# A change to a kernel

A Trainium2 kernel in raw Bass. Each change is traced through the code before it is run; then its result is given, and at the end why.

## The inputs

From the reference program:

~~~python
D_MODEL = 1024
BATCH = 1
SEQ = 256
DEPTH = 1
MOBA_HEADS = 8
MOBA_HEAD_DIM = 64
MOBA_BLOCK = 256
MOBA_TOPK = 3
MOBA_Q_CHUNK = 64
RG_WIDTH = D_MODEL
RG_BLOCKS = 16
RG_BLOCK_DIM = RG_WIDTH // RG_BLOCKS
RG_CONV = 4
RG_C = 8.0
RG_A_MIN = 0.9
RG_A_MAX = 0.999
DIFF_HEADS = 4
DIFF_HEAD_DIM = 64
DIFF_Q_BLOCK = 128
D_FF = 2816
FFN_CONV = 3
N_BRANCHES = 3
RMS_EPS = 1e-6
MOBA_WIDTH = MOBA_HEADS * MOBA_HEAD_DIM
DIFF_QK_WIDTH = DIFF_HEADS * 2 * DIFF_HEAD_DIM
DIFF_V_WIDTH = DIFF_HEADS * 2 * DIFF_HEAD_DIM
IN_WIDTHS = (MOBA_WIDTH, MOBA_WIDTH, MOBA_WIDTH, DIFF_QK_WIDTH, DIFF_QK_WIDTH, DIFF_V_WIDTH, RG_WIDTH, RG_WIDTH, N_BRANCHES * D_MODEL)
IN_COLS = sum(IN_WIDTHS)
_first_inputs = first_inputs
_narrow_inputs = first_inputs
DEPTH_2 = 2
POOL_WINDOWS = (2, 4, 8, 16)
N_POOL_GROUPS = 4
POOL_GROUP_DIM = D_MODEL // 16
POOL_WIDTH = N_POOL_GROUPS * POOL_GROUP_DIM
HEAD_DIM = 64
N_Q_HEADS = D_MODEL // 128
N_KV_HEADS = 2
GROUP = N_Q_HEADS // N_KV_HEADS
def setup_inputs(seed=0):
    out = dict(first_inputs(seed))
    for name, value in second_inputs(seed + 1).items():
        if name != "x":
            out[name + "_2"] = value
    return out
def setup_inputs(seed=0):
    import zlib
    import numpy as np
    out = dict(_drawn_inputs(seed))
    spreads = {}
    factors = {'pool_scale_2': 3.643, 'attn_sinks_2': 8.0}
    for name, (base, spread) in spreads.items():
        noise = np.random.default_rng([zlib.crc32(name.encode()), seed]).standard_normal(out[name].shape)
        drawn = base * np.exp(spread * noise) if base else spread * noise
        out[name] = jnp.asarray(drawn.astype(out[name].dtype))
    for name, factor in factors.items():
        out[name] = (out[name] * factor).astype(out[name].dtype)
    return out
~~~

## The kernel

This version passes the check below. Parts that the changes do not touch are left out, as marked.

~~~python
import math
from contextlib import ExitStack
import numpy as np
import concourse.bass as bass
from concourse import mybir
P = 128
S = 256
DM = 1024
KT = DM // P
HD = 64
FF = 2816
FT = FF // P
# ... lines 13 to 15 left out
MOBA_H, DIFF_H = 8, 4
ALPHA = (2 * LAYERS2) ** 0.25
RMS_EPS, LN_EPS = 1e-6, 1e-5
LAM_INIT = 0.8 - 0.6 * math.exp(-0.3 * 0)
# ... lines 20 to 27 stand in the diff
    def phase(name, array, tiles, parts):
        start[name] = len(units)
        for t in range(tiles):
            at = 0
            for n in parts:
                units.append((array, t, at, n))
                at += n
    phase("win1", "w_win1", WIN1, (8,))
    phase("merge1", "w_merge1", KT, (8, 8))
    phase("wout1", "w_out1", KT, (8,))
# ... lines 38 to 45 stand in the diff
    return units, start
UNITS, START = unit_table()
FFNS = ("1", "20", "21")
COLS = {}
def _columns():
    at = 0
# ... lines 52 to 86 left out
def schedule():
    slots = {}
    def at(n, *step):
        slots.setdefault(n, []).append(step)
# ... lines 91 to 116 left out
    for l in range(LAYERS2):
# ... lines 118 to 120 left out
        for i in range(4):
            at(b + 4 + i, "rope", l, 1 + i)
        for j in range(8):
            g = 16 + 8 * l + j
            at(b + 9 + 2 * j, "scores", g)
            at(b + 11 + 2 * j, "weights", MOBA_H + DIFF_H + 8 * l + j)
            at(b + 12 + 2 * j, "values", MOBA_H + DIFF_H + 8 * l + j)
# ... lines 128 to 134 stand in the diff
        at(b + 1 + i, name)
    order = ("rg_split", "rg_scan", "turn_v", "turn_v2", "rope", "weights", "scores", "values")
    for steps in slots.values():
        steps.sort(key=lambda s: order.index(s[0]) if s[0] in order else len(order))
    return slots
SLOTS = schedule()
def build(nc, args, out):
# ... lines 142 to 144 left out
    with ctx:
        def sb(name, shape, dt=f32, stack=ctx):
            return stack.enter_context(nc.sbuf_tensor(name, shape, dt))
# ... lines 148 to 153 left out
        xhi = sb("xhi", [P, KT, S], r32)
        xlo = sb("xlo", [P, KT, S], r32)
        yhi = sb("yhi", [P, 16, S], r32)
        ylo = sb("ylo", [P, 16, S], r32)
# ... lines 158 to 177 left out
        with ExitStack() as two:
            u2 = sb("u2", [P, 44, S], stack=two)
# ... lines 180 to 187 left out
        pads = sb("pads", [P, 4, 2, 16 + S])
# ... lines 189 to 215 left out
        unit_done = sem("unit_done")
        ones_set = sem("ones_set")
        dve_chain, act_chain, pool_chain = sem("dve_chain"), sem("act_chain"), sem("pool_chain")
        scored, logits, expd, weighted, turned, turn_read, valued, out_hi, out_read = (
# ... lines 220 to 237 left out
        branch_read, merged, m_hi, m_lo = sem("branch_read"), sem("merged"), sem("m_hi"), sem("m_lo")
        diff_sq, diff_sum, diff_root, diff_y, diff_hi, diff_lo = (
            sem(n) for n in ("diff_sq", "diff_sum", "diff_root", "diff_y", "diff_hi", "diff_lo"))
        copied = sem("copied")
        angles, sines, roped, lam_exp, prep = sem("angles"), sem("sines"), sem("roped"), sem("lam_exp"), sem("prep")
        pooled, pool_y, pool_hi, pool_lo = sem("pooled"), sem("pool_y"), sem("pool_hi"), sem("pool_lo")
        gconv, gconv_hi, gconv_lo = sem("gconv"), sem("gconv_hi"), sem("gconv_lo")
        stored = sem("stored")
        block = ctx.enter_context(nc.Block())
        def wait(eng, s, base, it=0, per=0):
            if isinstance(it, int):
                if base + it * per > 0:
                    eng.wait_ge(s, base + it * per)
            else:
                eng.wait_ge(s, it * per + base)
        def repeat(eng, name, count, per, body, peel_first=False):
            rounds = count // per
            lo, hi = (1 if peel_first else 0), rounds - 1
# ... lines 256 to 282 left out
        def tile(ten, t, it=0, per=0):
# ... lines 284 to 294 left out
        FREE, RESULT, counts = [], {}, {}
        def results(name, n, s):
            RESULT.setdefault(name, len(FREE))
            for _ in range(n):
                counts[s.name] = counts.get(s.name, 0) + 1
                FREE.append((s, counts[s.name]))
        results("win1", 24, copied)
        results("win1", KT, conv_done)
        results("win1", 4 * KT, copied)
        results("merge1", MERGE1, branch_read)
        results("wout1", KT, res_new)
# ... lines 306 to 313 stand in the diff
        def bank_of(r):
            return unit_bank[r % 3]
        def down_bank(name, t):
            return unit_bank[(RESULT[name] + t % 2) % 3]
        def copies_before(l):
            return 7 * KT + WIN2 * l
        BRANCH_BASE = {0: 0, KT: MERGE1, 2 * KT: MERGE1 + MERGE2}
        def branch_bank(r, which, t):
            return unit_bank[r % 3][:, which * S:(which + 1) * S] if which < 2 else (ps_stat, ps_misc)[t % 2][:, S:2 * S]
        def branch_part(base, t, branch):
            if branch == 0:
                return merged_tile(base, t)
# ... lines 326 to 331 stand in the diff
        XHI = {n: KT * i for i, n in enumerate(NORMS)}
        SUM = {n: i + 1 for i, n in enumerate(NORMS)}
        SQ = {"mix": 0, "ffn": KT // 2, "final": KT // 2 + KT}
        FIRST_SUMMED = KT - 2
        ACCQ = {n: FIRST_SUMMED - 1 + (KT - 2) * (i - 1) if i else 0 for i, n in enumerate(NORMS)}
# ... lines 337 to 356 left out
        def _(sp):
            for i in range(KT // 2):
                sp.dma_start(x[:, 2 * i:2 * i + 2, :], args["x"][:, 2 * i:2 * i + 2, :]).then_inc(load_x[i], 16)
            def load(n, it=0, per=0):
                array, t, first, blocks = UNITS[n]
                wait(sp, split_lo, n - RING + 1, it, per)
                tiles = per // len(DOWN_PARTS) if array.startswith("w_down") else per
                src = args[array][t:t + 1] if isinstance(it, int) else args[array][bass.ds(it * tiles + t, 1)]
                sp.dma_start(raw[:, n % RING, 0:blocks * P], src[:, :, first * P:(first + blocks) * P].rearrange(
                    "o p n -> (o p) n")).then_inc(arrived[n % RING], 16)
            def loads(name, count, per):
                repeat(sp, name, count, per, lambda n, i, it: load(n, it, per))
# ... lines 369 to 376 left out
            sp.dma_start(poolw[:], args["pool_w"]).then_inc(load_rg, 16)
            for n in range(RING, WIN1 + MERGE1):
                load(n)
            loads("wout1", KT, 3)
# ... lines 381 to 389 stand in the diff
            for t in range(KT):
                sp.wait_ge(*NORMED["ln21", t])
                sp.dma_start(out[:, t, :], x[:, t, :]).then_inc(stored, 16)
            sp.wait_ge(stored, 16 * KT)
        @block.gpsimd
        def _(pool):
            count = [0]
            def link(ins):
                count[0] += 1
                ins.then_inc(pool_chain, 1)
# ... lines 400 to 409 left out
            def step_pool_sums(l):
                link(pool.memset(pads[:, :, :, 0:16], 0.0))
                pool.wait_ge(copied, copies_before(l) + 8)
# ... lines 413 to 418 left out
                for g, (src, t) in enumerate(((pads[0:64, 1, 0, 16:16 + S], 0), (pads[64:128, 2, 0, 16:16 + S], 0),
                                              (pads[0:64, 3, 1, 16:16 + S], 1), (s16, 1))):
                    lo = 64 * (g % 2)
                    rc = const[lo:lo + 64, CONST["count"] + t * S:CONST["count"] + (t + 1) * S]
                    dst = u2[lo:lo + 64, 39 + t, :]
                    link(pool.tensor_tensor(dst, src, rc, ALU.mult))
                pool.tensor_tensor(u2[:, 39:41, :], u2[:, 39:41, :], pads[:, 0, :, 16:16 + S], ALU.subtract).then_inc(pooled, 1)
            def step_rg_input(t):
# ... lines 427 to 432 left out
                pool.tensor_scalar(u1[:, QA + t, :], u1[:, KC + t, :], 2.0, -1.0, ALU.mult, ALU.add).then_inc(rg_driven, 1)
# ... lines 434 to 438 left out
            def steps(n):
                for name, *a in SLOTS.get(n, []):
                    if name in STEPS:
                        STEPS[name](*a)
# ... lines 443 to 459 left out
            def merge(base, units):
                for t in range(KT):
                    m = merged_tile(base, t)
                    for branch in (2, 1):
                        done = units * t + (1 if units == 2 and branch == 2 else units)
                        pool.wait_ge(branch_read, BRANCH_BASE[base] + done)
                        ins = pool.tensor_tensor(m, m, branch_part(base, t, branch), ALU.add)
                        if branch == 1:
                            ins.then_inc(merged, 1)
                        else:
                            link(ins)
            def add_tile(t, sums, one, other, done, base):
                if t == 1:
                    pool.tensor_tensor(acc[:, sums, :], other, one, ALU.add).then_inc(done, 1)
                elif t > 1:
                    pool.wait_ge(done, base + t - 1)
                    pool.tensor_tensor(acc[:, sums, :], acc[:, sums, :], one, ALU.add).then_inc(done, 1)
            def low_parts(which, src):
                for t in POOL_LOW:
                    pool.wait_ge(*NORMED[which, t])
                    pool.wait_ge(x_hi, XHI[which] + t + 1)
                    pool.tensor_tensor(xlo[:, t, :], src[:, t, :], xhi[:, t, :].bitcast(f32), ALU.subtract).then_inc(x_lo_pool, 1)
# ... lines 482 to 488 left out
            def layer_norm(which):
# ... lines 490 to 497 left out
                for t in range(1, KT):
                    if t == KT - 1:
                        pool.wait_ge(dev_squared, KT * (i + 1))
                    pool.tensor_tensor(dev[:, t, :], dev[:, t, :], mean_rows, ALU.add).then_inc(recentred, 1)
            def keep(which):
                for t in range(KT):
                    pool.wait_ge(scaled, KT * LNI[which] + t + 1)
                    pool.tensor_scalar(x[:, t, :], dev[:, t, :], col(which[:3] + "_b" + which[3], t), None, ALU.add).then_inc(x_kept, 1)
            add_squares("mix")
            low_parts("mix", dev)
            for n in range(WIN1):
                steps(n)
            merge(0, 2)
            add_squares("ffn")
            low_parts("ffn", dev)
            ffn(0, "up1")
# ... lines 514 to 520 stand in the diff
                keep(f"ln1{l}")
                ffn(1 + l, f"up2{l}")
                layer_norm(f"ln2{l}")
                if l < LAYERS2 - 1:
                    keep(f"ln2{l}")
        @block.scalar
        def _(act):
            def hi_part(n, it=0, per=0):
                if n >= len(UNITS):
                    return
                blocks = UNITS[n][3]
                wait(act, arrived[n % RING], 16 * (n // RING + 1), it, 16 * per // RING)
                wait(act, unit_done, n - RING + 1, it, per)
                act.activation(whi[:, n % RING, 0:blocks * P], raw[:, n % RING, 0:blocks * P], ACT.Copy).then_inc(split_hi, 1)
            def norm_root(which, eps):
                if which in LNI:
                    act.wait_ge(var_ready, LNI[which] + 1)
                    src, scale = statistic(VAR), 1.0
                else:
                    act.wait_ge(summed, SUM[which])
                    src, scale = square_sums, 1.0 / DM
                act.activation(statistic(DEVIATION), src, ACT.Sqrt, scale=scale, bias=eps_col(eps)).then_inc(rooted, 1)
                if which in LNI:
                    act.wait_ge(mean_spread, LNI[which] + 1)
                    act.activation(mean_rows, spread_mean, ACT.Copy).then_inc(mean_copied, 1)
# ... lines 546 to 559 left out
            def norm_hi(which, src, after={}):
                for t in range(KT):
# ... lines 562 to 564 left out
                    act.activation(xhi[:, t, :], src[:, t, :], ACT.Copy).then_inc(x_hi, 1)
# ... lines 566 to 574 left out
            def step_prepare_sines():
                act.wait_ge(angles, 1)
                act.activation(rope_cs[:, 1, :], tmp[:, 0, :], ACT.Sin).then_inc(sines, 1)
                act.activation(rope_cs[:, 0, :], tmp[:, 0, :], ACT.Sin, scale=0.5).then_inc(sines, 1)
                act.wait_ge(prep, 2)
                act.activation(small[:, SP2:SP2 + KT], small[:, SP2:SP2 + KT], ACT.Exp, scale=-1.0).then_inc(lam_exp, 1)
                act.activation(small[:, LAMS + 2:LAMS + 4], small[:, LAMS:LAMS + 2], ACT.Exp).then_inc(lam_exp, 1)
            def step_turn_v(which, half):
                u = MISC[("turn_v", which, half)]
                act.wait_ge(misc_done, u + 1)
                act.activation((va, vc)[which][:, half, :], ps_misc[:], ACT.Copy).then_inc(misc_read, 1)
            def step_turn_v2(l):
                u = MISC[("turn_v2", l)]
                act.wait_ge(misc_done, u + 1)
                act.activation(u2[:, VT2, :], ps_misc[:, 0:S], ACT.Copy).then_inc(misc_read, 1)
# ... lines 590 to 600 left out
            def step_weights(w):
                act.wait_ge(turned, w + 1)
                wait(act, valued, w - 1)
                act.activation(probT[:, w % 2, :], ps_turn[:, 0:3 * P], ACT.Copy).then_inc(turn_read, 1)
            def step_values(w):
# ... lines 606 to 608 left out
                if w < 8:
                    act.activation(yhi[:, w // 2, :], ps_out[:, 0:S], ACT.Copy).then_inc(out_hi, 1)
                elif w < 12:
                    h = w - 8
                    act.activation(u1[:, KC + h, :], ps_out[:, 0:S], ACT.Square).then_inc(diff_sq, 1)
                    act.activation(u1[:, QC + h, :], ps_out[:, 0:S], ACT.Copy).then_inc(out_read, 1)
                else:
                    act.activation(yhi[:, 2 + ((w - 12) % 8) // 2, :], ps_out[:, 0:S], ACT.Copy).then_inc(out_hi, 1)
# ... lines 617 to 624 left out
            def step_diff_norm():
                for h in range(DIFF_H):
                    act.wait_ge(diff_y, h + 1)
                    act.activation(yhi[:, 12 + h, :], u1[:, QC + h, :], ACT.Copy).then_inc(diff_hi, 1)
            def step_rg_gates(t):
# ... lines 630 to 632 left out
                act.activation(tmp[:, t % 2, :], ps_misc[:, 0:S], ACT.Tanh, scale=0.5, bias=small[:, HBA + t:HBA + t + 1]).then_inc(rg_tanh, 1)
                act.activation(tmp[:, 2 + t % 2, :], ps_misc[:, S:2 * S], ACT.Tanh, scale=0.5, bias=small[:, HBX + t:HBX + t + 1]).then_inc(misc_read, 1)
# ... lines 635 to 637 left out
            def step_rg_gelu():
                act.wait_ge(copied, 4 * KT)
# ... lines 640 to 644 left out
            def step_rg_split(t):
                act.wait_ge(rg_hidden, t + 1)
                act.activation(yhi[:, 4 + t, :], u1[:, XR + t, :], ACT.Copy).then_inc(rg_hi, 1)
            def step_pool_mix(l):
                act.wait_ge(misc_done, MISC[("pool_mix", l)] + 1)
                for t in range(2):
                    act.activation(u2[:, 39 + t, :], ps_misc[:, t * S:(t + 1) * S], ACT.Copy, scale=col(f"pool_scale{l}", t)).then_inc(
# ... lines 652 to 654 left out
                act.activation(yhi[:, 0:2, :], u2[:, 39:41, :], ACT.Copy).then_inc(pool_hi, 1)
            def step_gated_conv(l, t):
                act.wait_ge(gconv, 2 * l + t + 1)
                act.activation(yhi[:, 6 + t, :], u2[:, XC + t, :], ACT.Copy).then_inc(gconv_hi, 1)
# ... lines 659 to 662 left out
            def steps(n, last):
                early = [s for s in SLOTS.get(n, []) if s[0] == "weights"]
                late = [s for s in SLOTS.get(n, []) if s[0] != "weights"]
                for name, *a in early:
                    STEPS[name](*a)
                if n < last:
                    hi_part(n + 3)
                for name, *a in late:
                    if name in STEPS:
                        STEPS[name](*a)
            for n in range(WIN1):
                act.wait_ge(unit_done, n + 1)
                ps = bank_of(n)[:, 0:S]
                if 24 <= n < 32:
                    t = n - 24
                    act.activation(u1[:, XR + t, :], ps, ACT.Identity, scale=col("rg_conv", 5 * t + 3),
                                   bias=col("rg_conv", 5 * t + 4)).then_inc(conv_start, 1)
                elif n < 40:
                    act.activation(u1[:, n if n < 24 else RGATE + n - 32, :], ps, ACT.Copy).then_inc(copied, 1)
                else:
# ... lines 683 to 688 stand in the diff
                        for u in range(per_tile):
                            hi_part(first + per_tile * t + u + 2)
# ... lines 691 to 698 stand in the diff
                    wait(act, res_new, RES[which] + t + 1, it, 2)
                    act.activation(tile(dev, t, it, 2), tile(x, t, it, 2), ACT.Square).then_inc(squared, 1)
                    return
                wait(act, centred, KT * LNI[which] + t + 1, it, 2)
                if not isinstance(it, int):
                    wait(act, added_q, ACCQ[which] + t - 1, it, 2)
# ... lines 705 to 713 stand in the diff
                        due = {3: [0], 4: [1, 2], 5: [3], 6: [4], 7: [5, 6]}.get(t, [])
                    else:
                        due = [t - 1] if t else []
                    for u in due:
                        square(which, u)
                square(which, KT - 1)
# ... lines 720 to 729 left out
            def ffn(f, name, cols, silu):
                def high(t, it=0):
                    wait(act, product, FT * f + t + 1, it, 3)
                    act.activation(tile(fhi, t, it, 3), tile(fprod, t % 3), ACT.Copy).then_inc(f_hi, 1)
                def body(n, i, it):
# ... lines 735 to 737 left out
                    wait(act, unit_done, n + 1, it, 6)
                    wait(act, product, p - 2, it, 3)
                    ps, dst = bank_of(RESULT[name] + i)[:, 0:S], (ugate, uval)[i % 2][:, r, :]
                    if silu:
                        act.activation(dst, ps, ACT.Copy, scale=tap(cols, 3, 2, i, it)).then_inc(conv_start, 1)
# ... lines 743 to 755 left out
            hi_part(START["up1"] + 2)
            norm_hi("ffn", dev)
            ffn(0, "up1", "ffn_1", False)
            down("down1", "final")
            norm_root("final", RMS_EPS)
            hi_part(START["win20"] + 2)
# ... lines 762 to 782 stand in the diff
                ffn(1 + l, f"up2{l}", f"ffn_2{l}", True)
                down(f"down2{l}", f"ln2{l}")
                norm_root(f"ln2{l}", LN_EPS)
                if l < LAYERS2 - 1:
                    hi_part(START[f"win2{l + 1}"] + 2)
                norm_shift(f"ln2{l}", l == LAYERS2 - 1)
        @block.tensor
        def _(pe):
            def product_of(ps, slot, block, hi, lo, first, last):
                w = slice(block * P, (block + 1) * P)
                pe.matmul(ps, whi[:, slot, w], hi, start=first, stop=False)
                pe.matmul(ps, whi[:, slot, w], lo, start=False, stop=False)
                return pe.matmul(ps, wlo[:, slot, w], hi, start=False, stop=last)
            def begin(n, result, it=0, per=0, rper=0, banks=3):
                wait(pe, split_lo, n + 1, it, per)
                if result is not None and result >= banks:
                    ahead = 0 if isinstance(it, int) else rper
                    done, count = FREE[result - banks + ahead]
                    wait(pe, done, count - ahead, it, rper)
            def warm(count, result):
                for _ in range(count):
                    pe.matmul(bank_of(result)[:, S:S + P], ones[:], ones[:], start=True, stop=True)
            def released(result):
# ... lines 806 to 812 stand in the diff
                        begin(n + u, result + u)
# ... lines 814 to 828 stand in the diff
            def token_sums(dst, sources):
                for h in range(2):
                    for i, (src, ready, count) in enumerate(sources):
                        if h == 0:
                            pe.wait_ge(ready, count)
                        mm = pe.matmul(dst[:, h:h + 1], src[:, h * P:(h + 1) * P], ones[:, 0:1], start=(i == 0),
# ... lines 835 to 847 left out
            def first_rms(which):
                warm(18, 0)
                mm = token_sums(square_sums, [(acc[:, 0, :], added_q, FIRST_SUMMED - 1), (dev[:, KT - 2, :], squared, KT // 2),
                                              (dev[:, KT - 1, :], dve_squared, KT // 2)])
                mm.then_inc(summed, 1)
# ... lines 853 to 874 left out
            def step_turn_v(which, half):
                u = MISC[("turn_v", which, half)]
                pe.wait_ge(copied, 12 * (which + 1))
                wait(pe, misc_read, u)
                for t in range(4):
                    mm = pe.transpose(ps_misc[:, t * P:(t + 1) * P], u1[:, (VA, VC)[which] + t, half * P:(half + 1) * P], ident)
                mm.then_inc(misc_done, 1)
            def step_turn_v2(l):
                u = MISC[("turn_v2", l)]
                pe.wait_ge(copied, copies_before(l) + 2)
                wait(pe, misc_read, u)
                for half in range(NQT):
                    mm = pe.transpose(ps_misc[:, half * P:(half + 1) * P], u2[:, V2, half * P:(half + 1) * P], ident)
                mm.then_inc(misc_done, 1)
            def step_rope(l, i):
                u = MISC[("rope", l, i)]
                tile = K2 if i == 0 else Q2 + i - 1
                pe.wait_ge(copied, copies_before(l) + tile + 1)
                wait(pe, misc_read, u)
                pe.matmul(ps_misc[:, 0:S], swap, u2[:, tile, :], start=True, stop=True).then_inc(misc_done, 1)
            def step_scores(j):
                u, q, k, qp, kp, slope = head(j)
                if j < 16:
                    pe.wait_ge(copied, 12 if j < 8 else 24)
# ... lines 899 to 905 left out
            def step_weights(w):
# ... lines 907 to 909 left out
                for i in range(3):
                    mm = pe.transpose(ps_turn[:, i * P:(i + 1) * P], prob[:, s, i * P:(i + 1) * P], ident)
                mm.then_inc(turned, 1)
            def step_values(w):
# ... lines 914 to 925 left out
                wait(pe, out_read, outs_before(w))
                pe.matmul(ps_out[off:off + m, 0:S], v[:, 0, c:c + m], probT[:, w % 2, 0:S], start=True, stop=False)
                pe.matmul(ps_out[off:off + m, P:S], v[:, 1, c:c + m], probT[:, w % 2, S:3 * P], start=False, stop=True).then_inc(valued, 1)
            def step_diff_stats():
# ... lines 930 to 932 left out
                pe.wait_ge(out_read, 8)
                for h in range(DIFF_H):
                    ps = (ps_misc, ps_out)[h // 2][:, (h % 2) * S:(h % 2) * S + S]
                    mm = pe.matmul(ps, ones[:], u1[:, KC + h, :], start=True, stop=True, skip_group_check=True)
                    if h == 1:
                        mm.then_inc(misc_done, 1)
                mm.then_inc(diff_sum, 1)
            def step_rg_gates(t):
# ... lines 941 to 945 left out
                for g in range(2):
                    mm = pe.matmul(ps_misc[:, g * S:(g + 1) * S], rgw[:, g * KT + t, :], u1[:, XR + t, :], start=True, stop=True,
                                   skip_group_check=True)
                mm.then_inc(misc_done, 1)
            def step_pool_mix(l):
# ... lines 951 to 953 left out
                for t in range(2):
                    mm = pe.matmul(ps_misc[:, t * S:(t + 1) * S], poolw[:, 2 * l + t, :], u2[:, 39 + t, :], start=True, stop=True,
                                   skip_group_check=True)
                mm.then_inc(misc_done, 1)
            STEPS = {"turn_v": step_turn_v, "turn_v2": step_turn_v2, "rope": step_rope, "scores": step_scores,
                     "weights": step_weights, "values": step_values, "diff_stats": step_diff_stats,
                     "rg_gates": step_rg_gates, "pool_mix": step_pool_mix}
            def steps(n):
# ... lines 962 to 988 stand in the diff
                def body(n, i, it):
                    r = RESULT[name] + i
                    if i < 2 and isinstance(it, int):
                        if i == 0:
                            ramp(n, r, lows(which))
                        return
                    plain(n, r, bank_of(r)[:, 0:S], it, 6, 6)
                repeat(pe, name, UPT, 6, body, peel_first=True)
            def down(name, f, which):
                def body(n, i, it):
# ... lines 999 to 1003 left out
                    for k in range(DOWN_PARTS[part]):
                        mm = product_of(down_bank(name, t)[:, 0:S], n % RING, k, fhi[:, k0 + k, :], flo[:, k0 + k, :],
                                        k0 + k == 0, k0 + k == FT - 1)
                    mm.then_inc(unit_done, 1)
# ... lines 1008 to 1019 left out
            merge(START["merge1"], RESULT["merge1"], [[(0, 4), (12, 4)], [(4, 8)]],
                  [(out_read, DIFF_H + MOBA_H // 2), (diff_lo, DIFF_H), (rg_lo, KT)])
            wout("wout1", 0, "ffn")
            rms("ffn", RESULT["up1"])
            up("up1", "ffn")
            down("down1", 0, "final")
            rms("final", RESULT["win20"])
# ... lines 1027 to 1038 stand in the diff
                down(f"down2{l}", 1 + l, f"ln2{l}")
                layer_norm(f"ln2{l}", RESULT[f"down2{l}"] + KT)
        @block.vector
        def _(dve):
            count = [0]
            def link(ins):
                count[0] += 1
                ins.then_inc(dve_chain, 1)
                dve.wait_ge(dve_chain, count[0])
            def lo_part(n, it=0, per=0):
                if n >= len(UNITS):
                    return
                w = slice(0, UNITS[n][3] * P)
                wait(dve, split_hi, n + 1, it, per)
                dve.tensor_tensor(wlo[:, n % RING, w], raw[:, n % RING, w], whi[:, n % RING, w].bitcast(f32), ALU.subtract) \
                    .then_inc(split_lo, 1)
            def low(dst, src, hi, done):
                dve.tensor_tensor(dst, src, hi.bitcast(f32), ALU.subtract).then_inc(done, 1)
            def on_diagonal(i, c, done):
                for h in range(2):
                    ins = dve.tensor_scalar(diag[:, i, h * P:(h + 1) * P], ident, statistic(c + h, 1), None, ALU.mult)
                ins.then_inc(done, 1)
            def invert(which, after=None):
# ... lines 1062 to 1066 left out
                if which in LNI:
                    dve.wait_ge(mean_copied, LNI[which] + 1)
                    dve.tensor_tensor(dev[:, 0, :], dev[:, 0, :], mean_rows, ALU.add).then_inc(recentred_dve, 1)
# ... lines 1070 to 1091 left out
            def layer_norm(which, last):
# ... lines 1093 to 1099 left out
                dve.scalar_tensor_tensor(statistic(VAR), square_sums, 1.0 / DM, statistic(MEAN2), ALU.mult, ALU.subtract).then_inc(var_ready, 1)
                invert(which)
                g, b = which[:3] + "_g" + which[3], which[:3] + "_b" + which[3]
                for s in range(KT + 2):
# ... lines 1104 to 1114 left out
                    if last and s >= 1 and s <= KT and dve_last(s - 1):
                        dve.wait_ge(scaled, KT * i + s)
                        dve.tensor_scalar(x[:, s - 1, :], dev[:, s - 1, :], col(b, s - 1), None, ALU.add).then_inc(normed_dve, 1)
# ... lines 1118 to 1234 left out
            def step_rg_gates(t):
                dve.wait_ge(misc_read, MISC[("rg_gates", t)] + 1)
                xr = u1[:, XR + t, :]
                dve.scalar_tensor_tensor(xr, tmp[:, 2 + t % 2, :], 1.0, xr, ALU.add, ALU.mult).then_inc(rg_in, 1)
# ... lines 1239 to 1243 left out
            def step_rg_scan(t):
                dve.wait_ge(rg_driven, t + 1)
                dve.tensor_tensor_scan(u1[:, VA + t, :], u1[:, QA + t, :], u1[:, XR + t, :], 0.0, ALU.mult, ALU.add).then_inc(rg_state, 1)
# ... lines 1247 to 1249 left out
            def step_rope(l, i):
# ... lines 1251 to 1256 left out
                dve.tensor_tensor(t, t, tmp[:, 3, :], ALU.add).then_inc(roped, 1)
            def step_pool_mix(l):
                dve.wait_ge(pool_hi, l + 1)
                dve.tensor_tensor(ylo[:, 0:2, :], u2[:, 39:41, :], yhi[:, 0:2, :].bitcast(f32), ALU.subtract).then_inc(pool_lo, 1)
            def step_gated_conv(l, t):
                dve.wait_ge(copied, copies_before(l) + 14)
# ... lines 1263 to 1269 left out
                dve.tensor_tensor(y, y, u2[:, GB + t, :], ALU.mult).then_inc(gconv, 1)
                dve.wait_ge(gconv_hi, 2 * l + t + 1)
                low(ylo[:, 6 + t, :], y, yhi[:, 6 + t, :], gconv_lo)
            STEPS = {"prepare_scalars": step_prepare_scalars, "prepare_turns": step_prepare_turns,
# ... lines 1274 to 1277 left out
                     "rg_split": step_rg_split, "rope": step_rope, "pool_mix": step_pool_mix, "gated_conv": step_gated_conv}
            def steps(n, last):
                for name, *a in SLOTS.get(n + 1, []):
                    if name == "weights":
                        STEPS[name](*a)
                if n < last:
                    lo_part(n + 3)
# ... lines 1285 to 1320 stand in the diff
                    residual(name, t, START[name] + t, alpha, bank_of(RESULT[name] + t))
                if which in LNI:
                    deviation(which, KT - 1)
            def up(f, name, cols, width):
                def body(n, i, it):
                    lo_part(n + 2, it, 6)
                    q = KT + UPT * f + i
                    dst = (ugate, uval)[i % 2][:, (i // 2) % 3, :]
                    ps = bank_of(RESULT[name] + i)
# ... lines 1330 to 1351 left out
            for n in range(WIN1):
                if 24 <= n < 32:
                    t = n - 24
                    ps, xr = bank_of(n), u1[:, XR + t, :]
# ... lines 1356 to 1361 left out
                steps(n, WIN1 - 1)
            merge(None, START["merge1"], RESULT["merge1"], [(0, 2), (1,)], 0)
            wout("wout1", "ffn", 1.0)
            rms("ffn", "norm_ffn_g", dev)
            up(0, "up1", "ffn_1", 4)
            down("down1", "final", 1.0)
# ... lines 1368 to 1377 stand in the diff
                layer_norm(f"ln2{l}", l == LAYERS2 - 1)
ROUND = 1.5 * 2.0 ** 23
def _two_pi_parts():
    parts, rest = [], 2 * math.pi
    for _ in range(4):
# ... lines 1383 to 1407 left out
def layout(g):
# ... lines 1409 to 1433 left out
    for l in range(LAYERS2):
        w_in = g["w_in_2"][l]
        u, q, k, v, xc, gb, gc, gates = np.split(w_in, np.cumsum([256, 512, 128, 128, 256, 256, 256]), 1)
# ... lines 1437 to 1462 left out
~~~

## The check

Each version is built for the chip and then run in the instruction-level simulator with its race detector on. The run must end, and the outputs must be finite and agree with the reference within bounds. A version can fail by a data race, a semaphore race, a deadlock, NaN or inf, wrong values, a read of memory that it has not written, or a refusal by the build. The simulator fills memory that was never written with NaN and refuses most reads of bytes that still belong to an earlier tile.

## Change 1, to the kernel above

~~~diff
--- before.py
+++ after.py
@@ -20,8 +20,16 @@
 MASKED = -1e30
 RING = 3
 WIN1, MERGE1 = 64, 16
-WIN2, MERGE2 = 38, 8
+WIN2, MERGE2 = 38, KT
 DOWN_PARTS = (8, 7, 7)
+def plan2():
+    gates = [[("in", 14 + KT * branch + t) for branch in range(3)] for t in range(KT)]
+    plan = [("in", t) for t in range(14)] + sum(gates[:4], [])
+    for i, t in enumerate(range(4, KT)):
+        plan += gates[t] + [("merge", 2 * i), ("merge", 2 * i + 1)]
+    return plan
+PLAN2 = plan2()
+MIX2 = len(PLAN2)
 DOWN = KT * len(DOWN_PARTS)
 def unit_table():
     units, start = [], {}
@@ -38,8 +46,8 @@
     phase("up1", "w_up1", UPT, (8,))
     phase("down1", "w_down1", KT, DOWN_PARTS)
     for l in range(LAYERS2):
-        phase(f"win2{l}", f"w_win2{l}", WIN2, (8,))
-        phase(f"merge2{l}", f"w_merge2{l}", KT, (8,))
+        start[f"win2{l}"] = len(units)
+        units += [(f"w_win2{l}" if kind == "in" else f"w_merge2{l}", t, 0, 8) for kind, t in PLAN2]
         phase(f"wout2{l}", f"w_out2{l}", KT, (8,))
         phase(f"up2{l}", f"w_up2{l}", UPT, (8,))
         phase(f"down2{l}", f"w_down2{l}", KT, DOWN_PARTS)
@@ -128,7 +136,7 @@
         at(b + 14, "pool_sums", l)
         at(b + 24, "pool_mix", l)
         for t in range(2):
-            at(b + 26 + t, "gated_conv", l, t)
+            at(b + 17 + 4 * t, "gated_conv", l, t)
     b = START["win1"]
     for i, name in enumerate(("prepare_scalars", "prepare_turns", "prepare_angles", "prepare_sines", "prepare_series",
                               "prepare_sum", "prepare_softplus", "prepare_cosines")):
@@ -306,8 +314,8 @@
         results("up1", UPT, conv_done)
         results("down1", KT, res_new)
         for l in range(LAYERS2):
-            results(f"win2{l}", WIN2, copied)
-            results(f"merge2{l}", MERGE2, branch_read)
+            for kind, _ in PLAN2:
+                results(f"win2{l}", 1, copied if kind == "in" else branch_read)
             results(f"wout2{l}", KT, res_new)
             results(f"up2{l}", UPT, conv_done)
             results(f"down2{l}", KT, res_new)
@@ -326,6 +334,8 @@
             return tmp[:, 2 * (t % 2) + branch - 1, :]
         def merged_tile(base, t):
             return u1[:, XR + t, :] if base == 0 else u2[:, 42 + t % 2, :]
+        def split_of(base):
+            return (xhi, xlo) if base == 0 else (yhi[:, KT:, :], ylo[:, KT:, :])
         def gate_tile(l, branch, t):
             return u1[:, GATE1 + branch * KT + t, :] if l is None else u2[:, GATE2 + branch * KT + t, :]
         NORMS = ("mix", "ffn", "final", "ln10", "ln20", "ln11", "ln21")
@@ -381,9 +391,8 @@
             loads("up1", UPT, 6)
             loads("down1", DOWN, 6)
             for l in range(LAYERS2):
-                for n in range(START[f"win2{l}"], START[f"merge2{l}"]):
+                for n in range(START[f"win2{l}"], START[f"wout2{l}"]):
                     load(n)
-                loads(f"merge2{l}", MERGE2, 3)
                 loads(f"wout2{l}", KT, 3)
                 loads(f"up2{l}", UPT, 6)
                 loads(f"down2{l}", DOWN, 6)
@@ -514,7 +523,7 @@
             add_squares("final")
             low_parts("final", x)
             for l in range(LAYERS2):
-                for n in range(START[f"win2{l}"], START[f"merge2{l}"]):
+                for n in range(START[f"win2{l}"], START[f"wout2{l}"]):
                     steps(n)
                 merge(KT * (1 + l), 1)
                 layer_norm(f"ln1{l}")
@@ -683,6 +692,9 @@
                     act.activation(u1[:, GATE1 + n - 40, :], ps, ACT.Tanh, scale=0.5,
                                    bias=small[:, HBG + n - 40:HBG + n - 39]).then_inc(copied, 1)
                 steps(n, WIN1 - 1)
+            def merged_hi(base, t):
+                act.wait_ge(merged, base + t + 1)
+                act.activation(split_of(base)[0][:, t, :], merged_tile(base, t), ACT.Copy, scale=0.5).then_inc(m_hi, 1)
             def merge(first, per_tile, base):
                 for t in range(KT + 1):
                     if t < KT:
@@ -691,8 +703,7 @@
                     t -= 1
                     if t < 0:
                         continue
-                    act.wait_ge(merged, base + t + 1)
-                    act.activation(xhi[:, t, :], merged_tile(base, t), ACT.Copy, scale=0.5).then_inc(m_hi, 1)
+                    merged_hi(base, t)
             merge(START["merge1"], 2, 0)
             def square(which, t, it=0):
                 if which not in LNI:
@@ -705,9 +716,10 @@
                 elif t >= 4:
                     act.wait_ge(added_q, ACCQ[which] + t - 2)
                 act.activation(square_place(t, it), tile(dev, t, it, 2), ACT.Square).then_inc(dev_squared, 1)
-            def wout(first, which):
+            def wout(first, which, begun=0):
                 for t in range(KT):
-                    hi_part(first + t + 2)
+                    if t >= begun:
+                        hi_part(first + t + 2)
                     if t == 0:
                         load_sqrt()
                     if which in LNI:
@@ -762,21 +774,23 @@
             norm_hi("final", x)
             for l in range(LAYERS2):
                 first = START[f"win2{l}"]
-                for i in range(WIN2):
-                    n = first + i
-                    act.wait_ge(unit_done, n + 1)
-                    ps = bank_of(RESULT[f"win2{l}"] + i)[:, 0:S]
-                    if i < 14:
-                        if i in (6, 7):
-                            dst = pads[:, 0, i - 6, 16:16 + S]
+                waiting = None
+                for p, (kind, t) in enumerate(PLAN2):
+                    n = first + p
+                    if kind == "in":
+                        act.wait_ge(unit_done, n + 1)
+                        ps = bank_of(RESULT[f"win2{l}"] + p)[:, 0:S]
+                        dst = pads[:, 0, t - 6, 16:16 + S] if t in (6, 7) else u2[:, t, :]
+                        if t < 14:
+                            act.activation(dst, ps, ACT.Copy).then_inc(copied, 1)
                         else:
-                            dst = u2[:, i, :]
-                        act.activation(dst, ps, ACT.Copy).then_inc(copied, 1)
-                    else:
-                        act.activation(u2[:, i, :], ps, ACT.Tanh, scale=0.5).then_inc(copied, 1)
-                    steps(n, first + WIN2 - 1)
-                merge(START[f"merge2{l}"], 1, KT * (1 + l))
-                wout(START[f"wout2{l}"], f"ln1{l}")
+                            act.activation(dst, ps, ACT.Tanh, scale=0.5).then_inc(copied, 1)
+                    steps(n, first + MIX2)
+                    if waiting is not None:
+                        merged_hi(KT * (1 + l), waiting)
+                    waiting = t if kind == "merge" else None
+                merged_hi(KT * (1 + l), KT - 1)
+                wout(START[f"wout2{l}"], f"ln1{l}", 1)
                 norm_root(f"ln1{l}", LN_EPS)
                 hi_part(START[f"up2{l}"] + 2)
                 norm_shift(f"ln1{l}", False)
@@ -806,7 +820,8 @@
                 pe.wait_ge(*FREE[result - 3])
             TOGETHER = [(u, k) for k in range(KT) for u in range(2)]
             LATER = [(u, k) for u in range(2) for k in range(5)] + TOGETHER[10:]
-            def ramp(n, result, ready, order=TOGETHER):
+            def ramp(n, result, ready, order=TOGETHER, split=(xhi, xlo)):
+                hi, lo = split
                 met = [0, 0]
                 for u, k in order:
                     if k == 0:
@@ -814,15 +829,16 @@
                     if k == max(met):
                         pe.wait_ge(*ready[k])
                     met[u] = k + 1
-                    mm = product_of(bank_of(result + u)[:, 0:S], (n + u) % RING, k, xhi[:, k, :], xlo[:, k, :], k == 0, k == KT - 1)
+                    mm = product_of(bank_of(result + u)[:, 0:S], (n + u) % RING, k, hi[:, k, :], lo[:, k, :], k == 0, k == KT - 1)
                     if k == KT - 1:
                         mm.then_inc(unit_done, 1)
-            def plain(n, result, ps, it=0, per=0, rper=0, ready=None):
+            def plain(n, result, ps, it=0, per=0, rper=0, ready=None, split=(xhi, xlo)):
+                hi, lo = split
                 begin(n, result, it, per, rper)
                 for k in range(KT):
                     if ready is not None:
                         pe.wait_ge(*ready[k])
-                    mm = product_of(ps, n % RING, k, xhi[:, k, :], xlo[:, k, :], k == 0, k == KT - 1)
+                    mm = product_of(ps, n % RING, k, hi[:, k, :], lo[:, k, :], k == 0, k == KT - 1)
                 mm.then_inc(unit_done, 1)
             def lows(which):
                 return [LOW[which, t] for t in range(KT)]
@@ -962,27 +978,30 @@
                 for name, *a in SLOTS.get(n, []):
                     if name in STEPS:
                         STEPS[name](*a)
+            def merge_unit(n, r, t, parts, ready):
+                begin(n, r)
+                if t == 0:
+                    for s, v in ready:
+                        pe.wait_ge(s, v)
+                b = 0
+                for which, (y, blocks) in enumerate(parts):
+                    ps = branch_bank(r, which, t)
+                    for k in range(blocks):
+                        mm = product_of(ps, n % RING, b, yhi[:, y + k, :], ylo[:, y + k, :], k == 0, k == blocks - 1)
+                        b += 1
+                mm.then_inc(unit_done, 1)
             def merge(first, result, units, ready):
                 n, r = first, result
                 for t in range(KT):
                     for parts in units:
-                        begin(n, r, banks=5 - len(units[0]))
-                        if t == 0:
-                            for s, v in ready:
-                                pe.wait_ge(s, v)
-                        b = 0
-                        for which, (y, blocks) in enumerate(parts):
-                            ps = branch_bank(r, which, t)
-                            for k in range(blocks):
-                                mm = product_of(ps, n % RING, b, yhi[:, y + k, :], ylo[:, y + k, :], k == 0, k == blocks - 1)
-                                b += 1
-                        mm.then_inc(unit_done, 1)
+                        merge_unit(n, r, t, parts, ready)
                         n, r = n + 1, r + 1
             def wout(name, base, which):
-                ramp(START[name], RESULT[name], [(m_lo, base + k + 1) for k in range(KT)])
+                split = split_of(base)
+                ramp(START[name], RESULT[name], [(m_lo, base + k + 1) for k in range(KT)], split=split)
                 for t in range(2, KT):
                     r = RESULT[name] + t
-                    plain(START[name] + t, r, bank_of(r)[:, 0:S])
+                    plain(START[name] + t, r, bank_of(r)[:, 0:S], split=split)
                     if t == 2 and which in LNI:
                         layer_norm_shift(which)
             def up(name, which):
@@ -1027,12 +1046,14 @@
             for l in range(LAYERS2):
                 name = f"win2{l}"
                 ramp(START[name], RESULT[name], lows("ln20" if l else "final"))
-                for i in range(2, WIN2):
-                    r = RESULT[name] + i
-                    plain(START[name] + i, r, bank_of(r)[:, 0:S])
-                    steps(START[name] + i)
-                merge(START[f"merge2{l}"], RESULT[f"merge2{l}"], [[(0, 2), (2, 4), (6, 2)]],
-                      [(out_read, 8 + 4 * (l + 1)), (pool_lo, l + 1), (gconv_lo, 2 * l + 2)])
+                for p, (kind, t) in enumerate(PLAN2):
+                    n, r = START[name] + p, RESULT[name] + p
+                    if kind == "merge":
+                        merge_unit(n, r, t, [(0, 2), (2, 4), (6, 2)],
+                                   [(out_read, 8 + 4 * (l + 1)), (pool_lo, l + 1), (gconv_lo, 2 * l + 2)])
+                    elif p > 1:
+                        plain(n, r, bank_of(r)[:, 0:S])
+                    steps(n)
                 wout(f"wout2{l}", KT * (1 + l), f"ln1{l}")
                 layer_norm(f"ln1{l}", RESULT[f"up2{l}"])
                 up(f"up2{l}", f"ln1{l}")
@@ -1285,36 +1306,40 @@
                 for name, *a in SLOTS.get(n, []):
                     if name in STEPS and name != "weights":
                         STEPS[name](*a)
+            def merged_lo(base, t):
+                dve.wait_ge(m_hi, base + t + 1)
+                hi, lo = split_of(base)
+                dve.scalar_tensor_tensor(lo[:, t, :], merged_tile(base, t), 0.5, hi[:, t, :].bitcast(f32), ALU.mult,
+                                         ALU.subtract).then_inc(m_lo, 1)
+            def gated(l, n, r, t, branches, base):
+                dve.wait_ge(unit_done, n + 1)
+                if t >= 2:
+                    dve.wait_ge(merged, base + t - 1)
+                    dve.wait_ge(m_lo, base + t - 1)
+                for which, branch in enumerate(branches):
+                    ins = dve.scalar_tensor_tensor(branch_part(base, t, branch), gate_tile(l, branch, t), 1.0,
+                                                   branch_bank(r, which, t), ALU.add, ALU.mult)
+                ins.then_inc(branch_read, 1)
             def merge(l, first, result, units, base):
-                def split(t):
-                    dve.wait_ge(m_hi, base + t + 1)
-                    dve.scalar_tensor_tensor(xlo[:, t, :], merged_tile(base, t), 0.5, xhi[:, t, :].bitcast(f32), ALU.mult,
-                                             ALU.subtract).then_inc(m_lo, 1)
                 n, r = first, result
                 for t in range(KT):
-                    for unit, branches in enumerate(units):
+                    for branches in units:
                         lo_part(n + 2)
-                        dve.wait_ge(unit_done, n + 1)
-                        if t >= 2:
-                            dve.wait_ge(merged, base + t - 1)
-                            dve.wait_ge(m_lo, base + t - 1)
-                        for which, branch in enumerate(branches):
-                            ins = dve.scalar_tensor_tensor(branch_part(base, t, branch), gate_tile(l, branch, t), 1.0,
-                                                           branch_bank(r, which, t), ALU.add, ALU.mult)
-                        ins.then_inc(branch_read, 1)
+                        gated(l, n, r, t, branches, base)
                         n, r = n + 1, r + 1
                     if t:
-                        split(t - 1)
-                split(KT - 1)
+                        merged_lo(base, t - 1)
+                merged_lo(base, KT - 1)
             def residual(name, t, n, alpha, bank, it=0, per=0, tiles=0):
                 wait(dve, unit_done, n + 1, it, per)
                 dve.scalar_tensor_tensor(tile(x, t, it, tiles), tile(x, t, it, tiles), alpha, as_tile(bank[:, 0:S]), ALU.mult, ALU.add) \
                     .then_inc(res_new, 1)
-            def wout(name, which, alpha):
+            def wout(name, which, alpha, begun=0):
                 if LNI.get(which, 0):
                     dve.wait_ge(x_kept, KT * LNI[which])
                 for t in range(KT):
-                    lo_part(START[name] + t + 2)
+                    if t >= begun:
+                        lo_part(START[name] + t + 2)
                     if which in LNI:
                         for u in {3: [0, 1], 4: [2, 3]}.get(t, [t - 1] if t > 4 else []):
                             deviation(which, u)
@@ -1368,10 +1393,17 @@
             rms("final", "final_g", x)
             for l in range(LAYERS2):
                 lo_part(START[f"win2{l}"] + 2)
-                for n in range(START[f"win2{l}"], START[f"merge2{l}"]):
-                    steps(n, START[f"merge2{l}"] - 1)
-                merge(l, START[f"merge2{l}"], RESULT[f"merge2{l}"], [(0, 1, 2)], KT * (1 + l))
-                wout(f"wout2{l}", f"ln1{l}", ALPHA)
+                waiting, base = None, KT * (1 + l)
+                for p, (kind, t) in enumerate(PLAN2):
+                    n = START[f"win2{l}"] + p
+                    if kind == "merge":
+                        gated(l, n, RESULT[f"win2{l}"] + p, t, (0, 1, 2), base)
+                    steps(n, START[f"wout2{l}"])
+                    if waiting is not None:
+                        merged_lo(base, waiting)
+                    waiting = t if kind == "merge" else None
+                merged_lo(base, KT - 1)
+                wout(f"wout2{l}", f"ln1{l}", ALPHA, 1)
                 layer_norm(f"ln1{l}", False)
                 up(1 + l, f"up2{l}", f"ffn_2{l}", 3)
                 down(f"down2{l}", f"ln2{l}", ALPHA)
~~~

### Trace

1. The hunks, in order.
- Constants: `MERGE2` becomes KT (8, unchanged in value). `plan2`, `PLAN2` and `MIX2` are new.
- `unit_table`: the win2 and merge2 units become one interleaved list under `win2{l}`. `merge2{l}` is gone.
- `schedule`: `gated_conv` moves from slots b+26, b+27 to b+17, b+21.
- `results`: FREE alternates `copied` and `branch_read` by kind.
- `split_of`: layer-2 merged splits go to `yhi/ylo[:, 8:16]` instead of `xhi/xlo`.
- SP: every mixed unit is loaded statically. Pool: the steps loop is longer.
- ACT: `merged_hi`, `begun`, and a mixed loop with `waiting`.
- PE: `split=` operands, `merge_unit` without `banks=`, and `steps(n)` at p 0 and 1 too.
- DVE: `merged_lo`, `gated`, and a mixed loop with `waiting`.

2. The plan by hand. Positions 0..13 are in-tiles. Positions 14..25 are the gates of t=0..3, three each.
- 26-28 gates[4], 29 merge0, 30 merge1.
- 31-33 gates[5], 34 merge2, 35 merge3.
- 36-38 gates[6], 39 merge4, 40 merge5.
- 41-43 gates[7], 44 merge6, 45 merge7.
MIX2 = 46 = 38 + 8, so `START["wout2{l}"]` is unchanged modulo RING. Per layer `copied` gains 38 and `branch_read` gains 8. `copies_before(l)` = 56 + 38l and `BRANCH_BASE` = 16, 24 therefore still agree.

3. Is the third-part PSUM bank safe without `banks=2`? Part 2 goes to `(ps_stat, ps_misc)[t % 2][:, S:2 * S]`. Merge2 at 34 reuses ps_stat from merge0 at 29. Its own begin waits FREE[31], which is `copied`. PE had already begun position 32, which waits FREE[29], the `branch_read` of merge0. Merge3 at 35 reuses ps_misc from 30, and position 33 waited FREE[30]. The last pair is the same: 42 waits FREE[39] before 44, and 43 waits FREE[40] before 45. `wait(pe, done, count - ahead, it, rper)` on PE's in-order queue closes it. merge1 computed banks 5-2=3 before, so the default is equal.

4. ps_misc against the slot steps: `pool_mix` at slot 24 uses both halves, and ACT reads them in its slot 24. PE at 30 waits FREE[27], a copy that ACT issues after that read. No printed misc step stands later than 24. The final values slot is 26 and uses ps_out. No collision appears.

5. Are gates ready when DVE reads them? `gated` waits `unit_done`, never `copied`. Merge0 at 29: PE waited FREE[26], and gates 14-16 are older. Merge6 at 44 uses 36-38, with FREE[41] waited. Merge7 at 45 uses 41, 42, 43, while PE waited only FREE[42]. The Tanh at 43 is not covered by that. Is there another chain? DVE at p=44 runs `gated`, then `steps` with `lo_part(47)`, which waits `split_hi` at 48. ACT issues `hi_part(47)` in its `steps` at p=44, after the Tanh of p=43. The Trainium skill's PSUM page calls the ScalarE queue strict FIFO. The kernel relies on the same reasoning in `gated`, where only the last instruction increments for several writes. DVE therefore passes the split of 47 before it reads gate 43. The condition `n < last` with last = 46 holds at 44, so the chain exists.

6. Weight ring. ACT at p issues `hi_part(n+3)`, waiting `unit_done` n+1. DVE issues `lo_part(n+3)` after it. At p=43, 44, 45 these prepare 46, 47, 48. The old `wout` at t=0 prepared first+2 = 48, and `begun=1` skips exactly that one on both engines. `hi_part` at merge positions has no preceding copy wait but carries its own `unit_done` wait. SP's load waits `split_lo`. No unit is split twice or missed.

7. Deadlock around merges. PE 29 waits `out_read`, `pool_lo`, `gconv_lo`, all produced in slots up to 26. DVE: gated(29), lo(32); gated(30), lo(33), merged_lo(0); p=31: lo(34), merged_lo(1). ACT: hi(32); hi(33), merged_hi(0); copy 31, hi(34), merged_hi(1). merged_hi(0) needs Pool's `merged`, which needs `branch_read` from gated(29), already issued. merged_hi(1) needs gated(30), which DVE issues before it waits for m_hi of tile 0. PE 31 needs lo(31), issued in DVE steps(28). PE 33 needs lo(33) and FREE[30], both ahead of merged_lo(0). Middle trip: gated(39), t=4, waits `merged` and `m_lo` base+3, that is tile 2; merged_lo(2) ran at p=35. Last: p=45 does gated(7), lo(48), merged_lo(6); merged_lo(7) follows the loop. ACT matches. Every cycle opens.

8. Tile reuse. `u2[:, 42 + t % 2]` is rewritten at t after `m_lo` base+t-1, so tile t-2 was read by ACT and DVE. The tmp slots are released by `merged` base+t-1. Attention and rope steps end before 29.

9. The new split destination. Merges read `yhi` blocks 0..7: (0,2), (2,4), (6,2). merged_hi writes 8..15, inside the 16 allocated. Does anything still read 8..15? merge1 read them through blocks (4,8) and (12,4), and ACT has since waited much later `unit_done` values. `wout` reads `split_of(KT*(1+l))`, the y pair, with `m_lo` base+k+1 per k in ramp; its plain units follow on PE. For base 0 the x pair is used by ACT, DVE and PE alike. Keeping x intact is also required, since gates at 31..43 still read xhi/xlo. In layer 1, ACT's write to yhi[8] follows the waits on wout20's units. Dtype r32 is the same as in xhi.

10. gated_conv earlier. It waits `copied` base+14, met after position 13. Slot 17 also has weights and scores; the sort puts both first on both engines, so DVE scores precede its wait on `gconv_hi`, and ACT scores precede its wait on `gconv`. Lines 1263-1269, with its scratch, are left out. The move passes it ahead of pool_mix on DVE; a hidden dependence on that order cannot be judged. Printed operands are XC, GB and y blocks 6, 7, none of which pool_sums writes.

11. PE `steps` at p=0, 1: a PE step there would formerly have been skipped while ACT or DVE waited on it, so none can be present. Pool's longer loop meets empty slots. No printed line uses `START["merge2{l}"]` any more. Weight rows: `("in", 14+8*branch+t)` indexes the same tiles, stored in `u2[:, t]`; tiles 6, 7 go to pads as before.

12. Nothing found fails. The riskiest access is DVE's read of gate tile 43 at merge7, ordered only by `wait(dve, split_hi, n + 1, it, per)` in `lo_part(47)`. Next is the unseen scratch of gated_conv. The forecast is that the version passes.

Verdict before the run: it passes the check (chance of passing: 84 in 100).

### Result

The version passed the check. It also gave the right result on a Trainium2 chip.

## Why change 1 passed

A near version failed with a data race:

~~~text
RaceCondition: Single-core race (core 0)
WRITE(xhi) without proper synchronization with prior op READ(xhi) which is PE instruction #4710, but this WRITE is only synchronized with PE instructions through #4707.
Prior Instruction I-9154 :  PE Matmult out=[dt.float32@bank0_set:[[512, 128], [1, 256]]] in=[dt.float32r@xhi_set:[[2048, 128], [1, 256]], dt.float32r@wlo_set+1024:[[3072, 128], [1, 128]]] start_tensor_calc=False stop_tensor_calc=False tile_size=(128, 128) tile_position=(0, 0) 
[cut]
~~~

From that version to this one:

~~~diff
--- before.py
+++ after.py
@@ -335,4 +335,6 @@
         def merged_tile(base, t):
             return u1[:, XR + t, :] if base == 0 else u2[:, 42 + t % 2, :]
+        def split_of(base):
+            return (xhi, xlo) if base == 0 else (yhi[:, KT:, :], ylo[:, KT:, :])
         def gate_tile(l, branch, t):
             return u1[:, GATE1 + branch * KT + t, :] if l is None else u2[:, GATE2 + branch * KT + t, :]
@@ -693,5 +695,5 @@
             def merged_hi(base, t):
                 act.wait_ge(merged, base + t + 1)
-                act.activation(xhi[:, t, :], merged_tile(base, t), ACT.Copy, scale=0.5).then_inc(m_hi, 1)
+                act.activation(split_of(base)[0][:, t, :], merged_tile(base, t), ACT.Copy, scale=0.5).then_inc(m_hi, 1)
             def merge(first, per_tile, base):
                 for t in range(KT + 1):
@@ -819,5 +821,6 @@
             TOGETHER = [(u, k) for k in range(KT) for u in range(2)]
             LATER = [(u, k) for u in range(2) for k in range(5)] + TOGETHER[10:]
-            def ramp(n, result, ready, order=TOGETHER):
+            def ramp(n, result, ready, order=TOGETHER, split=(xhi, xlo)):
+                hi, lo = split
                 met = [0, 0]
                 for u, k in order:
@@ -827,13 +830,14 @@
                         pe.wait_ge(*ready[k])
                     met[u] = k + 1
-                    mm = product_of(bank_of(result + u)[:, 0:S], (n + u) % RING, k, xhi[:, k, :], xlo[:, k, :], k == 0, k == KT - 1)
+                    mm = product_of(bank_of(result + u)[:, 0:S], (n + u) % RING, k, hi[:, k, :], lo[:, k, :], k == 0, k == KT - 1)
                     if k == KT - 1:
                         mm.then_inc(unit_done, 1)
-            def plain(n, result, ps, it=0, per=0, rper=0, ready=None):
+            def plain(n, result, ps, it=0, per=0, rper=0, ready=None, split=(xhi, xlo)):
+                hi, lo = split
                 begin(n, result, it, per, rper)
                 for k in range(KT):
                     if ready is not None:
                         pe.wait_ge(*ready[k])
-                    mm = product_of(ps, n % RING, k, xhi[:, k, :], xlo[:, k, :], k == 0, k == KT - 1)
+                    mm = product_of(ps, n % RING, k, hi[:, k, :], lo[:, k, :], k == 0, k == KT - 1)
                 mm.then_inc(unit_done, 1)
             def lows(which):
@@ -994,8 +998,9 @@
                         n, r = n + 1, r + 1
             def wout(name, base, which):
-                ramp(START[name], RESULT[name], [(m_lo, base + k + 1) for k in range(KT)])
+                split = split_of(base)
+                ramp(START[name], RESULT[name], [(m_lo, base + k + 1) for k in range(KT)], split=split)
                 for t in range(2, KT):
                     r = RESULT[name] + t
-                    plain(START[name] + t, r, bank_of(r)[:, 0:S])
+                    plain(START[name] + t, r, bank_of(r)[:, 0:S], split=split)
                     if t == 2 and which in LNI:
                         layer_norm_shift(which)
@@ -1304,5 +1309,6 @@
             def merged_lo(base, t):
                 dve.wait_ge(m_hi, base + t + 1)
-                dve.scalar_tensor_tensor(xlo[:, t, :], merged_tile(base, t), 0.5, xhi[:, t, :].bitcast(f32), ALU.mult,
+                hi, lo = split_of(base)
+                dve.scalar_tensor_tensor(lo[:, t, :], merged_tile(base, t), 0.5, hi[:, t, :].bitcast(f32), ALU.mult,
                                          ALU.subtract).then_inc(m_lo, 1)
             def gated(l, n, r, t, branches, base):
~~~

The easiest break is where the split merged tiles land. In layer 2, gate units at positions 31-33, 36-38 and 41-43 come after the first merge units at 29 and 30, and each reads all of `xhi` and `xlo`.

The near version's `merged_hi` wrote `xhi[:, t, :]`. At position 30, ACT's `hi_part` waits for the unit at 30, and then `merged_hi` writes tile 0. PE can already be in gate 31, and nothing orders that write after its reads.

The message fits: the write is ordered only through PE #4707, while #4710 reads `xhi` at offset 0 with `wlo_set+1024`. Likely #4710 is the third matmul of gate 31's block 0, three instructions after merge 30 ends. The printed part of the message does not name the writer. Waiting longer would only hide the other harm, since later gates still need the old `xhi`.

`split_of` returns `(yhi[:, KT:, :], ylo[:, KT:, :])` for layer 2. Merge units read y blocks 0..7 only, and the writes take 8..15. The readers in `wout` get the same pair through `split=`.

The deciding rule, from code and message: a buffer may be overwritten only after its last reader is ordered before the write. The checker showed the race. The near version on a chip is not run.

The trace in hindsight. The forecast was right. Step 9 decided it, with "Keeping x intact is also required, since gates at 31..43 still read xhi/xlo", though step 12 ranked the read of gate tile 43 as riskier. One claim is false: step 12 says that DVE's read of gate tile 43 is ordered only by `lo_part(47)`. At p=43 DVE already runs `lo_part(46)`, whose `split_hi` wait is met by the `hi_part(46)` that ACT issues after the Tanh of 43, so the read is ordered one position earlier as well. Recounted: 14 + 24 + 8 = 46 positions, `copies_before` 56 + 38l, branch bases 16 and 24, merges at 29, 30, 34, 35, 39, 40, 44, 45. Step 10 left open the omitted body of `gated_conv`; the pass settles it for this check. Step 11's claim that no PE step sits at positions 0 and 1 was an inference, partly on an omitted part of `schedule`; the result agrees with it.

To carry over. When units of a later phase are interleaved with units of an earlier one, list the last reader of every buffer the later phase overwrites, and check that the write goes elsewhere or is ordered after that reader.
